# A change to a kernel

A Trainium2 kernel in raw Bass. Each change is traced through the code before it is run; then its result is given, and at the end why.

## The inputs

From the reference program:

~~~python
D_MODEL = 1024
BATCH = 1
SEQ = 256
DEPTH = 1
HEAD_DIM = 64
RWKV_HEADS = 8
RWKV_WIDTH = RWKV_HEADS * HEAD_DIM
MOBA_HEADS = 8
MOBA_WIDTH = MOBA_HEADS * HEAD_DIM
DECAY_LORA = 64
AAA_LORA = 64
GATE_LORA = 160
MOBA_BLOCK = 256
MOBA_TOPK = 3
Q_CHUNK = 64
ROT_DIM = HEAD_DIM // 4
ROPE_THETA = 500000.0
D_FF = 2816
CONV_WIDTH = 3
NORM_EPS = 1e-6
GN_EPS = 64e-5
N_BRANCH = 2
RWKV_IN = 3 * RWKV_WIDTH + DECAY_LORA + AAA_LORA + GATE_LORA
MOBA_IN = 3 * MOBA_WIDTH
GATE_IN = N_BRANCH * D_MODEL
IN_COLS = RWKV_IN + MOBA_IN + GATE_IN
DEPTH_2 = 2
CHUNK = 64
Q_BLOCK = 128
N_MIXERS = 2
N_HEADS = 16
D_ATT = N_HEADS * HEAD_DIM
SSM_GROUP = 16
D_SSM = D_MODEL
N_GROUPS = D_SSM // SSM_GROUP
STATE = 64
_FF_RAW = -(-8 * D_MODEL // 3)
D_FF_2 = -(-_FF_RAW // 256) * 256
N_FOX = (DEPTH_2 + 1) // 2
N_S5 = DEPTH_2 // 2
EPS = 1e-6
DT_MIN = 1e-3
DT_MAX = 1e-1
_drawn_inputs = setup_inputs
def setup_inputs(seed=0):
    out = dict(first_inputs(seed))
    for name, value in second_inputs(seed + 1).items():
        if name != "x":
            out[name + "_2"] = value
    return out
def setup_inputs(seed=0):
    import zlib
    import numpy as np
    out = dict(_drawn_inputs(seed))
    spreads = {}
    factors = {'w_decay_up': 5.408,
     'rwkv_ln_g': 5.681,
     'rwkv_ln_b': 4.033,
     'q_norm_g': 8.0,
     'k_norm_g': 8.0,
     'ffn_conv_b': 3.472,
     'fox_q_gain_2': 4.602,
     'fox_k_gain_2': 4.59,
     's5_lam_re_2': 8.0,
     's5_c_re_2': 2.684,
     's5_c_im_2': 2.681,
     'mix_post_gain_2': 2.981,
     'ffn_pre_gain_2': 2.71,
     'ffn_post_gain_2': 3.9}
    for name, (base, spread) in spreads.items():
        noise = np.random.default_rng([zlib.crc32(name.encode()), seed]).standard_normal(out[name].shape)
        drawn = base * np.exp(spread * noise) if base else spread * noise
        out[name] = jnp.asarray(drawn.astype(out[name].dtype))
    for name, factor in factors.items():
        out[name] = (out[name] * factor).astype(out[name].dtype)
    return out
~~~

## The kernel

This version passes the check below. Parts that the changes do not touch are left out, as marked.

~~~python
from contextlib import ExitStack
import numpy as np
import concourse.bass as bass
from concourse import mybir
ALU = mybir.AluOpType
ACT = mybir.ActivationFunctionType
F32 = mybir.dt.float32
F32R = mybir.dt.float32r
BF16 = mybir.dt.bfloat16
I32 = mybir.dt.int32
AX = mybir.AxisListType.X
P = 128
S = 256
D = 1024
# ... lines 15 to 17 left out
TAIL = 4
# ... lines 19 to 22 left out
def stream_plan():
# ... lines 24 to 31 left out
    plan += [("dn0", 22, 512), ("dn1", 22, 512)]
# ... lines 33 to 35 left out
    for l in range(2):
# ... lines 37 to 43 left out
        plan += [(f"{l}dn0", 22, 512), (f"{l}dn1", 22, 512)]
# ... lines 45 to 68 left out
    def done(self, sem, *event, by=1):
        n = self.counts[id(sem)] = self.counts.get(id(sem), 0) + by
        assert self.values.get(event, (sem, n)) == (sem, n), event
        self.values[event] = (sem, n)
        return sem
    def also(self, event, same_as):
        self.values[event] = self.values[same_as]
    def at(self, *event):
        return self.values[event]
# ... lines 78 to 81 left out
        self.done, self.also = marks.done, marks.also
    def at(self, *event):
        return None, 0
# ... lines 85 to 89 left out
    def wait_ge(self, sem, value):
        if self.seen.get(id(sem), 0) < value:
            self.eng.wait_ge(sem, value)
            self.seen[id(sem)] = value
# ... lines 94 to 100 left out
        self.name, self.free, self.held = name, (), False
# ... lines 102 to 104 left out
def slab_list():
    slabs = []
    for name, nk, w in stream_plan():
        if name == "sg0":
            slabs += [(f"sg{c}", kp, w) for h_ in range(2) for c in range(2) for kp in (2 * h_, 2 * h_ + 1)]
        elif name != "sg1":
            slabs += [(name, kp, w) for kp in range(nk // 2)]
    return slabs
SLABS = slab_list()
def order_of_work():
    order = []
    def emit(*piece):
        order.append(piece)
    wps = [Bank(("w", i)) for i in range(4)]
    tps = [Bank(("t", i)) for i in range(4)]
    at = {"load": 0, "split": 0, "use": 0, "piece": 0}
# ... lines 121 to 132 left out
    def load_next():
        if at["load"] < len(SLABS):
            emit("load", at["load"])
            at["load"] += 1
    def split_next():
        if at["split"] < len(SLABS):
# ... lines 139 to 145 left out
    def stream(name, nk, acts, after=None, banks=None):
        if banks is None:
# ... lines 148 to 150 left out
        def use(n, kp, j, sub, done):
            assert SLABS[n][0:2] == (name, kp), (SLABS[n], name, kp)
            k = 2 * kp + sub
            first, last = k == 0, k == nk - 1
            emit("product", name, n, k, j, banks[j].name, acts.name, acts.k0, first, last, done,
                 both_sides(acts.tok[k])[j], banks[j].free if first else ())
        def beside():
            for g in list(background):
                if next(g, g) is g:
                    background.remove(g)
        nkp = nk // 2
        whole_kp = nkp if after is None else nkp - TAIL
        for kp in range(whole_kp):
            n = at["use"]
            while at["split"] <= min(n + LOOK, len(SLABS) - 1):
# ... lines 166 to 177 left out
        if after is not None:
            assert not pending
            n0 = at["use"]
            while at["split"] < n0 + TAIL:
                split_next()
            for j in range(2):
                for m in range(TAIL):
# ... lines 185 to 196 left out
    def whole(gen):
        while True:
            try:
                next(gen)
            except StopIteration as e:
                return e.value
    def settle():
        while background:
            whole(background.pop(0))
# ... lines 206 to 220 left out
    def to_acts(src, ready, acts, nk, gain=None, k0=0, extra=(), kbs=None):
        for kb in kbs or range(nk // 2):
            b, p, k = bank(), new(), k0 + 2 * kb
            emit("to_acts", p, src, kb, acts.name, acts.k0 + k, gain and (gain[0], gain[1] + k), b.name, b.free,
                 [kb_of(ready[j], kb) for j in range(2)], extra)
            acts.tok[k] = acts.tok[k + 1] = ("lo_of", p, 1)
            if gain is not None:
                acts.tok[k] = ("lo_of", p, 0)
# ... lines 229 to 248 left out
        return tuple(e for part in ready for e in part) if isinstance(ready, list) else (ready,)
# ... lines 250 to 260 left out
    def take(dst, name, j, c0, w, func, b, extra=()):
        assert norm["tok"] is not None
        emit("take", dst, name, j, c0, w, func, b.name, norm["tok"], extra)
        b.free = (("take", name, j),)
    emit("eps")
# ... lines 266 to 298 left out
    def attention(kind, nh, qk_t, v_t, step, toks=None):
        ob = None
        toks = [] if toks is None else toks
# ... lines 302 to 327 left out
    for i, name in enumerate(("mq", "mk")):
        banks = whole(stream(name, 8, main))
# ... lines 330 to 341 left out
    banks = whole(stream("mv", 8, main))
# ... lines 343 to 352 left out
        done = ()
# ... lines 354 to 381 left out
        b.free = (("key_sqrt",),)
# ... lines 383 to 402 left out
    def rwkv_inputs():
        jobs = []
        def work():
            while jobs and next(jobs[0], jobs) is jobs:
                jobs.pop(0)
        last_z = []
        for name, dst, w, m0, then in (("wl", "lor", 288, 12, decay_prep), ("wk", "zk", 512, 4, key_prep),
                                       ("wr", "zr", 512, 0, None), ("wv", "zv", 512, 8, bonus_prep)):
            g = stream(name, 8, main)
# ... lines 412 to 415 left out
            banks = whole(g)
# ... lines 417 to 422 left out
            if then is not None:
# ... lines 424 to 434 left out
    def gate_groups():
        for g in range(4):
            banks = yield from stream(f"g{g}", 8, main)
# ... lines 438 to 452 left out
        b.free = (("key_tokens", name),)
# ... lines 454 to 488 left out
        b.free = (("U", c),)
# ... lines 490 to 503 left out
    def branch_b():
        for c in range(2):
            bb = yield from stream(f"bb{c}", 4, ybA)
# ... lines 507 to 513 left out
        b.free = (("y_centre", kb),)
# ... lines 515 to 519 left out
    b.free = (("y_sqrt",),)
# ... lines 521 to 524 left out
        b.free = (("y_scaled", kb),)
# ... lines 526 to 529 left out
    for c in range(2):
        ba = whole(stream(f"ba{c}", 4, ya))
# ... lines 532 to 535 left out
    def residual(stage, names, nk, acts, first, between=None):
# ... lines 537 to 539 left out
        banks = whole(stream(names[0], nk, acts))
        for j in range(2):
            add(0, j, banks)
        if between is not None:
            pending.append(between)
        whole(stream(names[1], nk, acts, {(0, TAIL - 1): lambda b_: add(1, 0, b_), (1, 1): lambda b_: first(),
                                          (1, TAIL - 1): lambda b_: add(1, 1, b_)}))
    x1 = [[(("x", f"wo{c}", j),) for c in range(2)] for j in range(2)]
    first, second = turnover(x1, "norm2_g", 0)
    residual("wo", ["wo0", "wo1"], 8, main, first)
# ... lines 550 to 555 left out
            held[u] = (bank(), bank())
            for part, b, dst, name, c0 in ((0, held[u][0], a_dst, a_name, ca), (1, held[u][1], b_dst, b_name, cb)):
                b.held = True
                emit("conv_T", i, u, part, dst, name, c0, b.name, b.free)
            if u == n - 1:
                at_free[0] = at_free[1] = (("conv_T", i, u, 0), ("conv_T", i, u, 1))
        def copy_a(u):
            b = held[u][0]
            emit("conv_a", i, u, b.name, aT_free[u])
            b.free, b.held = (("conv_a", i, u),), False
        def convolve(u):
            emit("convolve", i, u, cv_free[u])
            aT_free[u] = (("convolve", i, u),)
        def gate(u):
            b = held[u][1]
            emit("conv_gate", i, u, b.name)
            b.free, b.held = (("conv_gate", i, u),), False
        def low(u):
            emit("conv_lo", i, u)
            cv_free[u] = (("conv_lo", i, u),)
            k = 4 * i + 2 * u
            ffn.tok[k] = ffn.tok[k + 1] = ("conv_lo", i, u)
        stages = [across, copy_a, convolve, lambda u: emit("conv_gelu", i, u), gate, lambda u: emit("conv_hi", i, u), low]
        for step in range(len(stages) + n - 1):
            for u in range(n):
                if 0 <= step - u < len(stages):
                    stages[step - u](u)
            yield
    def take_group(dst, name, banks, extra):
        for j in range(2):
            take(dst, name, j, 0, 512, "Copy", banks[j], extra)
    for i in range(5):
        banks = whole(stream(f"ua{i}", 8, main, {(0, 0): lambda b_, f=second: f()} if i == 0 else None))
        take_group("at0", f"ua{i}", banks, at_free[0])
        banks = whole(stream(f"ub{i}", 8, main))
        settle()
        take_group("at1", f"ub{i}", banks, at_free[1])
        background.append(conv_tiles(i, 2, "at0", f"ua{i}", 0, "at1", f"ub{i}", 0))
    banks = whole(stream("ut", 8, main))
    take_group("at0", "ut", banks, at_free[0])
    settle()
    background.append(conv_tiles(5, 1, "at0", "ut", 0, "at0", "ut", 256))
    x2 = [[(("x", f"dn{c}", j),) for c in range(2)] for j in range(2)]
    x2_all = tuple(e for j in range(2) for c in range(2) for e in x2[j][c])
    first, second = turnover(x2, "mix_pre", 0, early=(0, 1))
    residual("dn", ["dn0", "dn1"], 22, ffn, first, lambda: to_acts("x", x2, main, 8, gain=("mix_pre", 0), kbs=[0, 1]))
    gains = [0]
    gain_free = [()]
    def postnorm(names, nk, acts, then=None, begun=None):
        i = gains[0]
# ... lines 606 to 622 stand in the diff
                emit("post_add", i, c, j)
        def half_way(banks):
            take_in(1, 0, banks)
            close(0)
# ... lines 627 to 635 stand in the diff
        return done, second
    def swiglu(l, second, then=None):
        ffn = Acts(f"f{l + 1}")
        sg_free = [(), ()]
        def groups(i, ready):
            to_acts(f"sg{i % 2}", ready, ffn, 4, k0=4 * i)
            sg_free[i % 2] = (ffn.tok[4 * i + 3],)
        for i in range(5):
            name, dst = f"{l}ug{i}", f"sg{i % 2}"
            banks = whole(stream(name, 8, main, {(0, 2): lambda b_: second()} if i == 0 else None))
            for j in range(2):
                take(dst, name, j, 0, 512, "Silu", banks[j], sg_free[i % 2])
            up = f"{l}uu{i}"
            banks = whole(stream(up, 8, main))
            for j in range(2):
                emit("gate_up", dst, name, up, j, 0, 512, banks[j].name)
                banks[j].free = (("gate_up", up, j),)
            pending.append(lambda i=i, up=up: groups(i, [("gate_up", up, j) for j in range(2)]))
        name = f"{l}ut"
        banks = whole(stream(name, 8, main))
        for j in range(2):
            take("sg1", name, j, 0, 256, "Silu", banks[j], sg_free[1])
            emit("gate_up", "sg1", name, name, j, 256, 256, banks[j].name)
            banks[j].free = (("gate_up", name, j),)
        to_acts("sg1", [("gate_up", name, j) for j in range(2)], ffn, 2, k0=20)
        return postnorm([f"{l}dn0", f"{l}dn1"], 22, ffn, then)
    emit("fox_start", x2_all)
    told = {}
    def forget_gates():
        for _ in range(4):
            yield
        emit("forget_split")
        yield
        b = bank()
        b.held = True
        emit("forget_mm", b.name, b.free, tuple(e for k in range(8) for e in both_sides(main.tok[k])))
        while norm["tok"] is None:
            yield
        emit("forget_row", b.name, norm["tok"])
        yield
        emit("forget_take", b.name)
        b.free, b.held = (("forget_take",),), False
        yield
        emit("forget", 0, None)
        yield
        emit("forget", 1, None)
        yield
        emit("forget", 2, None)
        yield
        emit("forget", 3, None)
# ... lines 686 to 693 left out
    for i, name in enumerate(("fq", "fk")):
        for c in range(2):
            banks = whole(stream(f"{name}{c}", 8, main, {(0, 0): lambda b_, f=second: f()} if name == "fq" and c == 0 else None))
# ... lines 697 to 700 left out
    b.free = (("forget_q",),)
# ... lines 702 to 718 left out
    for c in range(2):
        banks = whole(stream(f"fv{c}", 8, main))
# ... lines 721 to 723 left out
    def fox_gates():
        for c in range(2):
            banks = yield from stream(f"fg{c}", 8, main)
# ... lines 727 to 730 left out
    way_out = stream("fo0", 8, main)
# ... lines 732 to 751 left out
    fillers.append(fox_out())
    half = [0]
    def step4():
        half[0] += 1
        if half[0] % 3 == 0 or half[0] > 30:
            fill()
    fox_ready = tuple(qk_t) + (("forget_q",), ("forget_part", 2), ("chead",))
    attention("f", 16, fox_ready, tuple(("take", f"fv{c}", j) for c in range(2) for j in range(2)), step4, q_o)
    gated_heads(3)
    finish()
    next(way_out)
    to_acts("fq", gated_ready(3), main, 8, kbs=[3])
    x3, second = postnorm(["fo0", "fo1"], 8, main, ("ffn_pre", 0), way_out)
    x3_all = tuple(e for j in range(2) for c in range(2) for e in x3[j][c])
    emit("s5_loads", x3_all)
    def s5_tables():
        for i in range(5):
            emit("s5_columns", i, x3_all)
            yield
        emit("c_compact")
        yield
        for k in range(3):
            for i in range(3):
                emit("c_power", k, i)
                yield
        for i in range(4):
            b = bank()
            emit("a_rows", i, b.name, b.free)
            b.free = (("a_rows", i),)
            yield
        emit("s5_skip")
        for k in (2, 1, 0):
            for i in range(6):
                emit("b_power", k, i)
                yield
                if at["use"] < down_slab:
                    yield
        for g in range(4):
            for i in range(6):
                emit("s5_angle", g, i)
                if i % 2:
                    yield
        while at["use"] < sine_slab:
            yield
        for g in range(4):
            emit("s5_sines", g)
            yield
        while at["use"] < dead_slab:
            yield
        emit("c_zero")
        for k in range(3):
# ... lines 803 to 809 stand in the diff
    k_bank = [None]
    def local_weights():
        for p in range(5):
            if p < 4:
                b = bank()
                emit("b_turn", p, b.name, b.free)
                b.free = (("b_turned", p),)
            if p:
                if p % 2:
                    k_bank[0] = bank()
                    k_bank[0].held = True
                emit("k_build", p - 1, k_bank[0].name, k_bank[0].free)
                if p % 2 == 0:
                    emit("k_table", p // 2 - 1, k_bank[0].name)
                    k_bank[0].free = (("k_table", p // 2 - 1),)
                    k_bank[0].held = False
            yield
    us_ready = [[(("take", f"si{c}", j),) for c in range(2)] for j in range(2)]
    u_t = [[], []]
    si_banks = wps[2 * wpair[0]:2 * wpair[0] + 2]
    background.append(local_weights())
    banks = whole(stream("si0", 8, main, {(0, 2): lambda b_, f=second: f()}))
    for j in range(2):
        take("h", "si0", j, 0, 512, "Copy", banks[j])
    soon.append(lambda: u_t[0].extend(heads_T("h", "uT", 8, us_ready, kbs=[0, 1])))
    bu = {}
    def drive(m_):
        bs = [bank() for _ in range(4)]
        emit("drive", m_, [b.name for b in bs], [b.free for b in bs], tuple(u_t[m_]))
        for q in range(4):
            bu[4 * m_ + q] = bs[q]
            bs[q].held = True
    def turn(n):
        b = bu.pop(n)
        emit("s5_turn", n, b.name)
        b.free, b.held = (("turn_im", n),), False
    y_banks = [None, None]
    def near(m_, banks):
        y_banks[m_] = banks
        emit("s5_near", m_, [b.name for b in banks], [b.free for b in banks])
    def parts(kb):
        b = y_banks[kb // 2][kb % 2]
        emit("s5_parts", kb, b.name)
        b.free = (("s5_gelu", kb),)
        main.tok[2 * kb] = main.tok[2 * kb + 1] = ("s5_lo", kb)
    def split_to(n):
        while at["split"] < min(at["use"] + TAIL, n):
            split_next()
    g = stream("si1", 8, main)
    next(g)
    next(g)
# ... lines 861 to 873 left out
    banks = whole(g)
# ... lines 875 to 907 left out
    sg = [stream("sg0", 8, main, banks=si_banks)]
# ... lines 909 to 915 left out
    sg.append(stream("sg1", 8, main, banks=b2))
# ... lines 917 to 930 left out
        b.free = (("glu_y", kb),)
        main.tok[2 * kb] = main.tok[2 * kb + 1] = ("glu_lo", kb)
    sigmoids(0, whole(sg[0]))
# ... lines 934 to 936 left out
    sigmoids(1, whole(sg[1]))
# ... lines 938 to 946 left out
def place(nc, ctx):
# ... lines 948 to 954 left out
    t.x = sb("x", [P, 2, D])
    t.h = sb("h", [P, 2, D])
# ... lines 957 to 960 left out
    t.eps = sb("eps", [P, 4])
    t.st = sb("st", [P, 64])
    t.nt = sb("nt", [P, 4, 64])
    t.bank = {}
# ... lines 965 to 967 left out
    t.acts = {"a": (a_hi, a_lo)}
    with ExitStack() as s1:
# ... lines 970 to 987 left out
        t.mss = t.st[:, 8:40].rearrange("p (i j h) -> p i j h", i=2, j=2)
# ... lines 989 to 1019 left out
    def hidden(name, stack):
        t.acts[name] = (sb(name + "_hi", [P, 22, S], F32R, stack), sb(name + "_lo", [P, 22, S], F32R, stack))
    with ExitStack() as s3:
        hidden("f0", s3)
        t.at = [sb(f"at{i}", [P, 2, 512], F32, s3) for i in range(2)]
        t.aT = [sb(f"aT{i}", [P, 2, S], F32, s3) for i in range(2)]
        t.cv = [sb(f"cv{i}", [P, 2, S], F32, s3) for i in range(2)]
    t.gain = sb("gain0", [P, D])
    t.sqj = sb("sqj", [P, 512])
    with ExitStack() as s4:
        t.fq, t.fk, t.fv, t.fgt = (sb(name, [P, 2, D], F32, s4) for name in ("fq", "fk", "fv", "fgt"))
# ... lines 1031 to 1092 left out
def s5_unit(t, n):
# ... lines 1094 to 1096 left out
    tt = slice(16 * m_ + q, 16 * m_ + q + 13, 4)
    cosines, sines = (x[:, tt, :].unsqueeze(2).to_broadcast([P, 4, 2, 64]) for x in (t.ct, t.stb))
    return a, b, flat, cosines, sines, tt
def sync_program(eng, nc, t, s, m, A, out, order):
# ... lines 1101 to 1124 left out
    def load(n):
        name, kp, w = SLABS[n]
# ... lines 1127 to 1138 left out
    def load_gain(i, free):
        wait_all(free)
        fetch(t.gain[:, :], A["post"][i:i + 1, :].to_broadcast([P, D]), s.gain, "post_gain", i)
# ... lines 1142 to 1159 left out
def scalar_program(eng, nc, t, s, m, order):
    activate = nc.scalar.activation
# ... lines 1162 to 1170 left out
    def split(n):
        w = 2 * SLABS[n][2]
# ... lines 1173 to 1177 left out
    def to_acts(p, src, kb, acts, k, gain, b, freed, ready, extra):
        hi = t.acts[acts][0]
        act.wait_ge(*m.at("turned", p))
        wait_all(extra)
        if gain is None:
            activate(hi[:, k:k + 2, :], by2(t.bank[b][:, :]), ACT.Copy).then_inc(m.done(s.act_out, "hi_of", p, 1), 1)
            return
        for sub in range(2):
            activate(hi[:, k + sub, :], t.bank[b][:, sub * S:(sub + 1) * S], ACT.Copy, scale=vcol(t, gain[0], gain[1] + sub)).then_inc(
                m.done(s.act_out, "hi_of", p, sub), 1)
    @part
    def turn_side(p, j, kb, gname, g0, b, freed, ready):
        hi = t.acts["a"][0]
        act.wait_ge(*m.at("turned", p))
        for sub in range(2):
            k = 2 * kb + sub
            activate(hi[:, k, j * P:(j + 1) * P], t.bank[b][:, sub * P:(sub + 1) * P], ACT.Copy, scale=vcol(t, gname, g0 + k)).then_inc(
                m.done(s.act_out, "hi_of", p, sub), 1)
    @part
    def square_sum(r, j, waits):
        wait_all(waits)
        activate(t.h[:, j, :], t.x[:, j, :], ACT.Square, accum_out=t.st[:, j:j + 1]).then_inc(m.done(s.act_out, "square_sum", r, j), 1)
    @part
    def take(dst, name, j, c0, w, func, b, r, extra):
# ... lines 1202 to 1205 left out
        activate(t.dst[dst][:, j, c0:c0 + w], t.bank[b][:, 0:w], f, scale=t.st[:, 2 + j:3 + j]).then_inc(m.done(s.act_out, "take", name, j), 1)
# ... lines 1207 to 1225 left out
    def heads_T(p, src, dst, kb, gain, b, freed, ready, extra):
# ... lines 1227 to 1229 left out
        if dst == "uT":
            act.wait_ge(*m.at("grp", "0dn1", 1))
            activate(d.rearrange("p k (s j) -> p k s j", s=4), o3.rearrange("p k (j s) -> p k s j", s=4), ACT.Copy).then_inc(m.done(s.act_out, "heads_T", p), 1)
        elif gain is None:
            activate(d, o3, ACT.Copy).then_inc(m.done(s.act_out, "heads_T", p), 1)
        else:
            g = t.fgq[:, 0:1] if gain == "fgq" else vcol(t, "fox_g", 1)
            activate(d, o3, ACT.Copy, scale=g).then_inc(m.done(s.act_out, "heads_T", p), 1)
    @part
    def scored(kind, h_, b):
# ... lines 1240 to 1244 left out
        activate(prob[:, 0:P], t.bank[b][:, 0:P], ACT.Exp, bias=nb[:, 0:1], accum_out=rs[:, 0:1]).then_inc(m.done(s.act_out, "exp_0", kind, h_), 1)
        activate(prob[:, P:3 * P], t.bank[b][:, P:3 * P], ACT.Exp, bias=nb[:, 1:2], accum_out=rs[:, 1:2]).then_inc(
# ... lines 1247 to 1261 left out
    def lora_up(kb, banks, freed, z):
        for what, name in enumerate(("decay", "aaa", "gate")):
            for sub in range(2):
# ... lines 1265 to 1267 left out
                if what == 0:
                    activate(t.tm[:, i, :], o, ACT.Sigmoid, bias=vcol(t, "decay_bias", i)).then_inc(m.done(s.act_out, name, i), 1)
                elif what == 1:
                    activate(t.av[:, i, :], o, ACT.Sigmoid, bias=vcol(t, "aaa_bias", i)).then_inc(m.done(s.act_out, name, i), 1)
# ... lines 1272 to 1274 left out
    def decay_exp():
        act.wait_ge(*m.at("log_decay"))
        activate(t.Wn[:, :, :], t.Wp[:, :, 1:P + 1], ACT.Exp, scale=E05).then_inc(m.done(s.act_out, "Wn"), 1)
        act.wait_ge(*m.at("Wn"))
        activate(t.Wp[:, :, :], t.Wp[:, :, :], ACT.Exp, scale=-E05).then_inc(m.done(s.act_out, "Wp"), 1)
    @part
    def key_squares(z):
        wait_all(z)
        act.wait_ge(*m.at("cs", 3, 1))
        for i in range(4):
            activate(t.tm[:, i, :], t.zk[:, i, :], ACT.Square, scale=vcol(t, "k_k", i)).then_inc(m.done(s.act_out, "key_square", i), 1)
    @part
    def key_root(b, freed):
        act.wait_ge(*m.at("key_sums"))
        activate(t.r8[:, :], t.bank[b][0:8, 0:S], ACT.Sqrt).then_inc(m.done(s.act_out, "key_sqrt"), 1)
# ... lines 1290 to 1304 left out
        act.wait_ge(*m.at("left", c, l, g))
        if l == 5:
            activate(t.M1[64:P, 4 * g:4 * g + 4, 0:64], t.bank[b][64:P, 0:S].rearrange("p (h s) -> p h s", h=4), ACT.Copy).then_inc(
                m.done(s.act_out, "M1", c, l, g), 1)
            return
        activate(t.M1[:, 4 * g:4 * g + 4, :], by4(t.bank[b][:, :]), ACT.Copy).then_inc(m.done(s.act_out, "M1", c, l, g), 1)
    @part
    def right_side(c, banks, freed):
        for par in range(2):
            d = t.RU.rearrange("p (t a v) -> p t a v", t=4, a=2)[:, :, par, :]
            act.wait_ge(*m.at("right", c, par))
            activate(d, t.bank[banks[par]][:, 0:256].rearrange("p (t v) -> p t v", t=4), ACT.Copy).then_inc(m.done(s.act_out, "RU", c, par), 1)
    @part
    def solve(c, b, freed):
        act.wait_ge(*m.at("solve", c))
        activate(t.U, t.bank[b][:, :], ACT.Copy).then_inc(m.done(s.act_out, "U", c), 1)
    @part
    def rwkv_out(c, banks, freed):
        act.wait_ge(*m.at("rwkv_y", c))
        for u in range(2):
            r = slice(64 * u, 64 * u + 64)
            activate(t.Y[r, :, c * P:(c + 1) * P], t.bank[banks[u]][r, :].rearrange("p (t s) -> p t s", t=4), ACT.Copy).then_inc(
                m.done(s.act_out, "Y", c, u), 1)
    @part
    def y_square(kb):
        k2 = slice(2 * kb, 2 * kb + 2)
        act.wait_ge(*m.at("y_centre", kb))
        activate(t.Y2[:, k2, :], t.Y[:, k2, :], ACT.Square).then_inc(m.done(s.act_out, "y_square", kb), 1)
    @part
    def y_root(b, freed):
        act.wait_ge(*m.at("y_norms"))
        activate(t.r8[:, :], t.bank[b][0:8, 0:S], ACT.Sqrt, bias=t.eps[0:8, 1:2], scale=1.0 / 64).then_inc(m.done(s.act_out, "y_sqrt"), 1)
    @part
    def y_scale(kb, b, freed):
        act.wait_ge(*m.at("y", kb))
        act.wait_ge(*m.at("grp", "g3", 1))
        activate(t.acts["a"][0][:, 4 + 2 * kb:6 + 2 * kb, :], t.Y[:, 2 * kb:2 * kb + 2, :], ACT.Copy).then_inc(m.done(s.act_out, "y_hi", kb), 1)
    @part
    def conv_a(i, u, b, free):
        act.wait_ge(*m.at("conv_T", i, u, 0))
        wait_all(free)
        activate(t.aT[u][:, :, :], by2(t.bank[b][:, :]), ACT.Copy).then_inc(m.done(s.act_out, "conv_a", i, u), 1)
    @part
    def conv_gelu(i, u):
        act.wait_ge(*m.at("convolve", i, u))
        activate(t.cv[u][:, :, :], t.cv[u][:, :, :], ACT.Gelu).then_inc(m.done(s.act_out, "conv_gelu", i, u), 1)
    @part
    def conv_hi(i, u):
        k = 4 * i + 2 * u
        act.wait_ge(*m.at("conv_gate", i, u))
# ... lines 1355 to 1369 stand in the diff
        activate(t.wfh[:, :, :, :], t.wf[:, :, :].unsqueeze(2).to_broadcast([P, 8, 8, 16]), ACT.Copy).then_inc(m.done(s.act_out, "forget_wh"), 1)
    @part
    def forget_take(b):
        act.wait_ge(*m.at("forget_row"))
        activate(t.fc[:, 3, :], t.bank[b][0:16, S:2 * S], ACT.Copy).then_inc(m.done(s.act_out, "forget_root"), 1)
    @part
    def forget(i, b):
        f0, f1 = t.fc[:, 0, :], t.fc[:, 1, :]
        if i == 0:
            act.wait_ge(*m.at("forget_take"))
            activate(f0, f0, ACT.Identity, bias=vcol(t, "b_f", 0, 16)).then_inc(m.done(s.act_out, "forget_in"), 1)
        elif i == 1:
            act.wait_ge(*m.at("forget_abs"))
            activate(f1, f1, ACT.Exp, scale=-1.0).then_inc(m.done(s.act_out, "forget_exp"), 1)
        elif i == 2:
            act.wait_ge(*m.at("forget_exp"))
            act.wait_ge(*m.at("eps", 2))
            activate(f1, f1, ACT.Ln, bias=t.eps[0:16, 2:3]).then_inc(m.done(s.act_out, "forget_ln"), 1)
    @part
    def forget_q(b, freed):
        act.wait_ge(*m.at("forget_qT"))
        activate(t.cqt[:, :, :], t.bank[b][:, 0:32].rearrange("p (j h) -> p j h", j=2), ACT.Copy).then_inc(m.done(s.act_out, "forget_q"), 1)
    @part
    def s5_columns(i, x3):
        if i == 0:
            act.wait_ge(*m.at("con"))
            wait_all(x3)
            activate(t.pr[:, 0, :], vcols(t, "log_dt", 32), ACT.Exp).then_inc(m.done(s.act_out, "s5_dt"), 1)
            act.wait_ge(*m.at("s5_log_mag"))
            activate(t.pr[:, 1, :], t.pr[:, 9, :], ACT.Exp).then_inc(m.done(s.act_out, "s5_mag"), 1)
            activate(t.pr[:, 12, :], t.pr[:, 9, :], ACT.Exp, scale=4.0).then_inc(m.done(s.act_out, "s5_mag4"), 1)
        elif i == 2:
            act.wait_ge(*m.at("one_cos"))
            activate(t.pr[:, 14, :], t.pr[:, 10, :], ACT.Sin).then_inc(m.done(s.act_out, "cosine"), 1)
            act.wait_ge(*m.at("one_sin"))
            activate(t.pr[:, 15, :], t.pr[:, 9, :], ACT.Sin).then_inc(m.done(s.act_out, "sine"), 1)
    @part
    def c_compact():
        src = t.bt[1][:, :, :, :].rearrange("p k r g -> p (k r g)").rearrange("p (i r c) -> p i r c", i=32, r=2)
        act.wait_ge(*m.at("cz"))
        for g in range(2):
            rows, cols = slice(64 * g, 64 * g + 64), slice(16 * g, 16 * g + 16)
            activate(t.cc[0][rows, :, :, :], src[rows, :, :, cols], ACT.Copy).then_inc(m.done(s.act_out, "c_compact", g), 1)
    @part
    def a_rows(i, b, freed):
        act.wait_ge(*m.at("a_rows_mm", i))
        activate(t.bt[0][:, 2 * i:2 * i + 2, :, :], t.bank[b][:, :].rearrange("p (k r g) -> p k r g", k=2, r=2), ACT.Copy).then_inc(
            m.done(s.act_out, "a_rows", i), 1)
    @part
    def s5_sines(g):
# ... lines 1420 to 1425 left out
    def c_spread(k):
        act.wait_ge(*m.at("c_power", k))
        act.wait_ge(*m.at("slab", SLABS.index(("0dn1", 5, 512))))
# ... lines 1429 to 1453 left out
    def s5_parts(kb, b):
# ... lines 1455 to 1459 left out
        activate(t.acts["a"][0][:, 2 * kb:2 * kb + 2, :], y2, ACT.Copy).then_inc(m.done(s.act_out, "s5_hi", kb), 1)
# ... lines 1461 to 1465 left out
    def glu(kb, b, freed):
        act.wait_ge(*m.at("glu_y", kb))
        activate(t.acts["a"][0][:, 2 * kb:2 * kb + 2, :], t.uT[:, 2 * kb:2 * kb + 2, :], ACT.Copy).then_inc(m.done(s.act_out, "glu_hi", kb), 1)
# ... lines 1469 to 1471 left out
def vector_program(eng, nc, t, s, m, order):
    V = nc.vector
# ... lines 1474 to 1482 left out
    def after_last():
        dve.wait_ge(*m.last(s.dve_out))
    def rsqrt(dst, src, n, scale, add, *event):
        mm_, xh, tt = t.nt[:, 0, 0:n], t.nt[:, 1, 0:n], t.nt[:, 2, 0:n]
        y = t.nt[:, 3, 0:n]
        V.tensor_scalar(mm_, src, scale, add, ALU.mult, ALU.add).then_inc(m.done(s.dve_out, "rsqrt_m", *event), 1)
        V.tensor_scalar(xh, src, scale * 0.5, add * 0.5, ALU.mult, ALU.add).then_inc(m.done(s.dve_out, "rsqrt_half", *event), 1)
        dve.wait_ge(*m.at("rsqrt_m", *event))
        V.tensor_scalar(tt.bitcast(I32), mm_.bitcast(I32), 1, None, ALU.logical_shift_right).then_inc(m.done(s.dve_out, "rsqrt_bits", *event), 1)
        dve.wait_ge(*m.at("rsqrt_bits", *event))
        V.tensor_scalar(y.bitcast(I32), tt.bitcast(I32), -1.0, float(RSQ), ALU.mult, ALU.add).then_inc(m.done(s.dve_out, "rsqrt_y", *event), 1)
        for i in range(3):
            after_last()
            V.tensor_tensor(tt, y, y, ALU.mult).then_inc(m.done(s.dve_out, "rsqrt_square", i, *event), 1)
            after_last()
            V.tensor_tensor(tt, tt, xh, ALU.mult).then_inc(m.done(s.dve_out, "rsqrt_xy", i, *event), 1)
            after_last()
            V.scalar_tensor_tensor(dst if i == 2 else y, tt, 1.5, y, ALU.subtract, ALU.mult).then_inc(
                m.done(s.dve_out, *(event if i == 2 else ("rsqrt_step", i, *event))), 1)
    @part
    def split(n):
        w = 2 * SLABS[n][2]
# ... lines 1505 to 1508 left out
    def to_acts(p, src, kb, acts, k, gain, b, freed, ready, extra):
        hi, lo = t.acts[acts]
        if gain is None:
# ... lines 1512 to 1520 left out
    def turn_side(p, j, kb, gname, g0, b, freed, ready):
        hi, lo = t.acts["a"]
# ... lines 1523 to 1528 left out
    def root(r):
        for j in range(2):
            dve.wait_ge(*m.at("square_sum", r, j))
        rsqrt(t.st[:, 2:4], t.st[:, 0:2], 2, 1.0 / D, 1e-6, "root", r)
# ... lines 1533 to 1568 left out
    def head_roots(kind):
        dve.wait_ge(*m.at("head_sums", kind, 1, 0 if kind == "m" else 1, 1))
        if kind == "m":
            rsqrt(t.mrs[:, :], t.st[:, 8:40], 32, 1.0 / 64, 1e-6, "head_roots", "m")
        else:
            rsqrt(t.frr[:, :], t.fss[:, :], 64, 1.0 / 64, 1e-6, "head_roots", "f")
# ... lines 1575 to 1615 left out
    def heads_out(kind, q, ob):
# ... lines 1617 to 1620 left out
        V.reciprocal(r4, r4).then_inc(m.done(s.dve_out, "sums_inv", kind, q), 1)
# ... lines 1622 to 1637 left out
    def decay_scan(z):
        wait_all(z)
        V.memset(t.cs[:, :, 0:1], 0.0).then_inc(m.done(s.dve_out, "cs0"), 1)
        one = t.eps[:, 2:3].to_broadcast([P, P])
        dve.wait_ge(*m.at("decay", 3))
        dve.wait_ge(*m.at("eps", 2))
# ... lines 1644 to 1648 left out
    def decay_exp():
# ... lines 1650 to 1653 left out
        V.reciprocal(t.fac[:, 0, :], t.Wp[:, 1:8:2, 0]).then_inc(m.done(s.dve_out, "fac0"), 1)
# ... lines 1655 to 1657 left out
    def key_root(b, freed):
# ... lines 1659 to 1661 left out
        V.reciprocal(t.r8[:, :], t.r8[:, :]).then_inc(m.done(s.dve_out, "key_unit"), 1)
# ... lines 1663 to 1763 left out
    def y_root(b, freed):
        dve.wait_ge(*m.at("y_sqrt"))
        V.reciprocal(t.r8[:, :], t.r8[:, :]).then_inc(m.done(s.dve_out, "y_root"), 1)
# ... lines 1767 to 1769 left out
        dve.wait_ge(*m.at("y_spread", kb))
        dve.wait_ge(*m.at("y_gain", kb))
        V.tensor_tensor(y2, y2, by2(t.bank[b][:, :]), ALU.mult).then_inc(m.done(s.dve_out, "y_scaled", kb), 1)
        dve.wait_ge(*m.at("out_bias", 2 * kb + 1))
        after_last()
        V.tensor_tensor(y2, y2, t.bon[:, 2 * kb:2 * kb + 2, :], ALU.add).then_inc(m.done(s.dve_out, "y", kb), 1)
    @part
    def y_low(kb):
        hi, lo = t.acts["a"]
        k2 = slice(4 + 2 * kb, 6 + 2 * kb)
        dve.wait_ge(*m.at("y_hi", kb))
        V.tensor_tensor(lo[:, k2, :], t.Y[:, 2 * kb:2 * kb + 2, :], hi[:, k2, :].bitcast(F32), ALU.subtract).then_inc(
            m.done(s.dve_out, "y_low", kb), 1)
    @part
    def branch_a(c, j, b):
        d, t2 = t.h[:, j, c * 512:(c + 1) * 512], t.ua[2 * c + j]
        dve.wait_ge(*m.at("grp", f"ba{c}", j))
        dve.wait_ge(*m.at("take", f"g{c}", j))
        V.tensor_tensor(t2, t.bank[b][:, :], t.gates[:, j, c * 512:(c + 1) * 512], ALU.mult).then_inc(m.done(s.dve_out, "branch_a", c, j), 1)
        dve.wait_ge(*m.at("branch_b", c, j))
        after_last()
        V.tensor_tensor(d, d, t2, ALU.add).then_inc(m.done(s.dve_out, "branches", c, j), 1)
    @part
    def add_residual(name, c, j, b):
        xs = t.x[:, j, c * 512:(c + 1) * 512]
        dve.wait_ge(*m.at("grp", name, j))
        V.tensor_tensor(xs, xs, t.bank[b][:, :], ALU.add).then_inc(m.done(s.dve_out, "x", name, j), 1)
    @part
    def convolve(i, u, cvfree):
        dve.wait_ge(*m.at("conv_a", i, u))
        wait_all(cvfree)
        for sub in range(2):
            k = 4 * i + 2 * u + sub
            a_, c_ = t.aT[u][:, sub, :], t.cv[u][:, sub, :]
            w0, w1, w2, bi = (vcol(t, n_, k) for n_ in ("conv_w0", "conv_w1", "conv_w2", "conv_b"))
            V.tensor_scalar(c_, a_, w2, bi, ALU.mult, ALU.add).then_inc(m.done(s.dve_out, "tap_2", i, u, sub), 1)
            after_last()
            V.scalar_tensor_tensor(c_[:, 1:S], a_[:, 0:S - 1], w1, c_[:, 1:S], ALU.mult, ALU.add).then_inc(m.done(s.dve_out, "tap_1", i, u, sub), 1)
            after_last()
            event = ("convolve", i, u) if sub else ("convolve_0", i, u)
            V.scalar_tensor_tensor(c_[:, 2:S], a_[:, 0:S - 2], w0, c_[:, 2:S], ALU.mult, ALU.add).then_inc(m.done(s.dve_out, *event), 1)
    @part
    def conv_gate(i, u, b):
        dve.wait_ge(*m.at("conv_gelu", i, u))
        dve.wait_ge(*m.at("conv_T", i, u, 1))
        V.tensor_tensor(t.cv[u][:, :, :], t.cv[u][:, :, :], by2(t.bank[b][:, :]), ALU.mult).then_inc(m.done(s.dve_out, "conv_gate", i, u), 1)
    @part
    def conv_lo(i, u):
        hi, lo = t.acts["f0"]
        k = 4 * i + 2 * u
        dve.wait_ge(*m.at("conv_hi", i, u))
# ... lines 1821 to 1841 stand in the diff
        dve.wait_ge(*m.at("post_root", i, j))
        dve.wait_ge(*m.at("post_times", i, c, j))
        V.scalar_tensor_tensor(xs, hs, t.st[:, 46 + j:47 + j], xs, ALU.mult, ALU.add).then_inc(m.done(s.dve_out, "post", i, c, j), 1)
    @part
    def gate_up(dst, name, up, j, c0, w, b):
        d = t.dst[dst][:, j, 0:w]
        dve.wait_ge(*m.at("grp", up, j))
        dve.wait_ge(*m.at("take", name, j))
        V.scalar_tensor_tensor(d, t.bank[b][:, c0:c0 + w], t.st[:, 2 + j:3 + j], d, ALU.mult, ALU.mult).then_inc(
            m.done(s.dve_out, "gate_up", up, j), 1)
    @part
    def fox_start(x2):
        wait_all(x2)
        V.tensor_scalar(t.fgq[:, :], vcol(t, "fox_g", 0), 0.125, None, ALU.mult).then_inc(m.done(s.dve_out, "fgq"), 1)
    f0, f1, f2, f3 = (t.fc[:, i, :] for i in range(4))
    @part
    def forget_split():
        dve.wait_ge(*m.at("forget_wh"))
        V.tensor_tensor(t.wfl[:, :, :, :], t.wf[:, :, :].unsqueeze(2).to_broadcast([P, 8, 8, 16]), t.wfh[:, :, :, :].bitcast(F32), ALU.subtract).then_inc(m.done(s.dve_out, "forget_wl"), 1)
    @part
    def forget_take(b):
        dve.wait_ge(*m.at("forget_mm"))
        dve.wait_ge(*m.at("forget_root"))
        V.tensor_tensor(f0, t.bank[b][0:16, 0:S], f3, ALU.mult).then_inc(m.done(s.dve_out, "forget_take"), 1)
    @part
    def forget(i, b):
        if i == 0:
            dve.wait_ge(*m.at("forget_in"))
            V.scalar_tensor_tensor(f1, f0, -1.0, f0, ALU.mult, ALU.max).then_inc(m.done(s.dve_out, "forget_abs"), 1)
        elif i == 2:
            dve.wait_ge(*m.at("forget_in"))
            V.tensor_scalar(f0, f0, 0.0, None, ALU.min).then_inc(m.done(s.dve_out, "forget_min"), 1)
        elif i == 3:
            dve.wait_ge(*m.at("forget_ln"))
            dve.wait_ge(*m.at("forget_min"))
            V.tensor_tensor(f0, f0, f1, ALU.subtract).then_inc(m.done(s.dve_out, "log_forget"), 1)
        elif i == 4:
            dve.wait_ge(*m.at("log_forget"))
            V.tensor_tensor_scan(f2, t.eps[0:16, 2:3].to_broadcast([16, S]), f0, 0.0, ALU.mult, ALU.add).then_inc(
                m.done(s.dve_out, "forget_sums"), 1)
            after_last()
            V.tensor_scalar(f3, f2, -1.0, None, ALU.mult).then_inc(m.done(s.dve_out, "forget_rest", -1), 1)
    @part
    def forget_part(i):
        dve.wait_ge(*m.at("forget_rest", i - 1))
        dve.wait_ge(*m.at("cparts0"))
        V.tensor_copy(t.cparts[32 * i:32 * i + 16, :], f3).then_inc(m.done(s.dve_out, "forget_part", i), 1)
    @part
    def forget_rest(i):
        dve.wait_ge(*m.at("forget_part", i))
# ... lines 1892 to 1902 left out
    def s5_columns(i, x3):
# ... lines 1904 to 1932 left out
        elif i == 3:
# ... lines 1934 to 1944 left out
            V.reciprocal(den, den).then_inc(m.done(s.dve_out, "inv_den"), 1)
# ... lines 1946 to 1998 left out
    def c_power3():
# ... lines 2000 to 2003 left out
        dve.wait_ge(*m.at("grp", "0dn1", 1))
# ... lines 2005 to 2065 left out
    def s5_parts(kb, b):
        hi, lo = t.acts["a"]
# ... lines 2068 to 2071 left out
    def glu(kb, b, freed):
        hi, lo = t.acts["a"]
# ... lines 2074 to 2082 left out
def gpsimd_program(eng, nc, t, s, m, order):
# ... lines 2084 to 2093 left out
    def eps():
        for i, v in enumerate((1e-6, 64e-5, 1.0, 0.0)):
            G.memset(t.eps[:, i:i + 1], v).then_inc(m.done(s.pool_out, "eps", i), 1)
# ... lines 2097 to 2182 left out
    def c_zero():
        pool.wait_ge(*m.at("slab", SLABS.index(("0dn1", 5, 512))))
# ... lines 2185 to 2191 left out
    def c_power3():
        pool.wait_ge(*m.at("grp", "0dn1", 1))
# ... lines 2194 to 2199 left out
        for i in range(2):
            first = t.rd[i].rearrange("p (k r j) -> p (k r) j", k=4, r=2)[:, :, 0:1]
            pool.wait_ge(*m.last(s.pool_out))
            G.memset(first, 0.0).then_inc(m.done(s.pool_out, "decay_zero", i), 1)
    @part
    def s5_angle(g, i):
        c, st = t.ct[:, 8 * g:8 * g + 8, :], t.stb[:, 8 * g:8 * g + 8, :]
        if i == 0:
            pool.wait_ge(*m.at("b_power", 0))
            G.tensor_tensor(st, wide(t.pr[:, 13, 8 * g:8 * g + 8], 64), const(t, "iota", 64).unsqueeze(1).to_broadcast([P, 8, 64]),
                            ALU.mult).then_inc(m.done(s.pool_out, "angle", g), 1)
        elif i == 1:
            pool.wait_ge(*m.at("angle_round", g))
            G.tensor_tensor(st, st, c, ALU.subtract).then_inc(m.done(s.pool_out, "angle_rest", g), 1)
# ... lines 2214 to 2237 left out
def tensor_program(eng, nc, t, s, m, order):
# ... lines 2239 to 2250 left out
    def product(name, n, k, j, b, acts, k0, first, last, done, ready, freed):
        w, sub = SLABS[n][2], k % 2
        wh, wl = (a[:, sub * w:(sub + 1) * w] for a in (t.whi[n % NH], t.wlo[n % NR]))
        xh, xl = (a[:, k0 + k, j * P:(j + 1) * P] for a in t.acts[acts])
# ... lines 2255 to 2258 left out
        T.matmul(o, xh, wh, start=first, stop=False)
        T.matmul(o, xl, wh, start=False, stop=False)
        mm = T.matmul(o, xh, wl, start=False, stop=last)
# ... lines 2262 to 2276 left out
    def to_acts(p, src, kb, acts, k, gain, b, freed, ready, extra):
# ... lines 2278 to 2290 left out
    def scores(kind, i, banks, freed, ready):
# ... lines 2292 to 2294 left out
        for j in range(2):
            for u in range(2):
                wait_all(freed[u])
                r, nk = slice(64 * u, 64 * u + 64), P * (j + 1)
                T.matmul(t.bank[banks[u]][:, P * j:P * j + nk], qT[r, i, j * P:(j + 1) * P], kT[r, i, 0:nk], start=j == 0, stop=False)
        for u in range(2):
            o, h_ = t.bank[banks[u]], 2 * i + u
            if kind == "f":
                for j in range(2):
                    nk = P * (j + 1)
                    T.matmul(o[:, P * j:P * j + nk], t.chead[0:96, h_:h_ + 1].to_broadcast([96, P]), t.cparts[0:96, 0:nk], start=False, stop=False)
# ... lines 2306 to 2544 left out
    def forget_mm(b, freed, ready):
# ... lines 2546 to 2548 left out
        o, (ah, al) = t.bank[b][:, 0:S], t.acts["a"]
# ... lines 2550 to 2556 left out
    def forget_row(b, r):
        pe.wait_ge(*m.at("root", r))
        for j in range(2):
            mm = T.matmul(t.bank[b][0:16, S + j * P:S + (j + 1) * P], t.st[:, 2 + j:3 + j].to_broadcast([P, 16]), t.con[:, 0:P], start=True, stop=True)
# ... lines 2561 to 2661 left out
        self.pe_sums, self.pe_side = make("pe_sums"), make("pe_side")
        self.act_hi, self.act_out = make("act_hi"), make("act_out")
        self.dve_lo, self.dve_out = make("dve_lo"), make("dve_out")
# ... lines 2665 to 2723 left out
def arrays_of(inputs):
    I = {k: np.asarray(v) for k, v in inputs.items()}
# ... lines 2726 to 2796 left out
    for name, nk, w in stream_plan():
        a = src[name]
        assert a.shape == (nk * P, w), (name, a.shape)
        out["w_" + name] = a.reshape(nk // 2, 2, P, w).transpose(0, 2, 1, 3).reshape(nk // 2, P, 2 * w)
    return {k: np.ascontiguousarray(v) for k, v in out.items()}
def kernel(**inputs):
# ... lines 2803 to 2807 left out
    out = nc.dram_tensor("out_x", (S, D), F32, kind="ExternalOutput").ap()
    program(nc, A, out)
    r = run_bass_kernel_spmd(nc, [{"in_" + k: a for k, a in arrays.items()}], core_ids=[0])
    return r.results[0]["out_x"].reshape(1, S, D)
~~~

## The check

Each version is built for the chip and then run in the instruction-level simulator with its race detector on. The run must end, and the outputs must be finite and agree with the reference within bounds. A version can fail by a data race, a semaphore race, a deadlock, NaN or inf, wrong values, a read of memory that it has not written, or a refusal by the build. The simulator fills memory that was never written with NaN and refuses most reads of bytes that still belong to an earlier tile. The race detector takes semaphore waits and drains, with what follows from them, as order. Queue order serves between TensorE's matmuls and transposes, except in the row-tile case below; on another engine it does not order a compute instruction's write after an earlier compute instruction's read, whatever the distance. It also counts as data races, when nothing orders them, two engines on one PSUM bank and 32-partition quadrant, reads included; two matmuls from different row tiles of one tiling mode into one bank and quadrant; and two Pool instructions in which different Q7 cores both read or both write the same 16 partitions, the cores being counted from each operand's start partition. A wait on an engine's compute instruction covers its earlier compute instructions. Most reads of SBUF or PSUM bytes last written under another tensor's name are refused, padding included.

## Change 1, to the kernel above

~~~diff
--- before.py
+++ after.py
@@ -606,17 +606,11 @@
         gains[0] += 1
         emit("load_gain", i, gain_free[0])
         done = [[(("post", i, c, j),) for c in range(2)] for j in range(2)]
-        def take_in(c, j, banks, between=None):
+        def take_in(c, j, banks):
             b = banks[j]
-            if between is None:
-                emit("post_square", i, names[c], c, j, b.name, False)
-                emit("post_times", i, names[c], c, j, b.name, True)
-                b.free = (("post_times", i, c, j),)
-            else:
-                emit("post_times", i, names[c], c, j, b.name, False)
-                between()
-                emit("post_square", i, names[c], c, j, b.name, True)
-                b.free = (("post_square", i, c, j),)
+            emit("post_square", i, names[c], c, j, b.name)
+            emit("post_times", i, names[c], c, j, b.name)
+            b.free = (("post_times", i, c, j),)
         def close(j):
             emit("post_root", i, j)
             for c in range(2):
@@ -627,9 +621,11 @@
         banks = whole(begun or stream(names[0], nk, acts))
         for j in range(2):
             take_in(0, j, banks)
+        for j in range(2):
+            emit("post_bias", i, j)
         first, second = turnover(done, *then) if then is not None else (lambda: None, None)
-        banks = whole(stream(names[1], nk, acts, {(0, TAIL - 1): half_way}))
-        take_in(1, 1, banks, first)
+        banks = whole(stream(names[1], nk, acts, {(0, TAIL - 1): half_way, (1, 2): lambda b_: first()}))
+        take_in(1, 1, banks)
         close(1)
         gain_free[0] = tuple(("post_times", i, c, j) for c in range(2) for j in range(2))
         norm["h"] = tuple(("post", i, c, j) for c in range(2) for j in range(2))
@@ -803,7 +799,7 @@
             emit("c_spread", k)
             yield
     down_slab = SLABS.index(("0dn0", 0, 512))
-    sine_slab, dead_slab = down_slab + 14, SLABS.index(("0dn1", 6, 512)) + 1
+    sine_slab, dead_slab = down_slab + 3, SLABS.index(("0dn1", 6, 512)) + 1
     background.append(s5_tables())
     x4, second = swiglu(0, second, ("mix_pre", 8))
     settle()
@@ -1355,15 +1351,24 @@
         activate(t.acts["f0"][0][:, k:k + 2, :], t.cv[u][:, :, :], ACT.Copy).then_inc(m.done(s.act_out, "conv_hi", i, u), 1)
     last_square = []
     @part
-    def post_square(i, name, c, j, b, after_times):
+    def post_square(i, name, c, j, b):
         act.wait_ge(*m.at("grp", name, j))
         if last_square:
             act.wait_ge(*m.at(*last_square[-1]))
-        if after_times:
-            act.wait_ge(*m.at("post_times", i, c, j))
         activate(t.sqj[:, :], t.bank[b][:, :], ACT.Square, accum_out=t.st[:, 40 + 2 * j + c:41 + 2 * j + c]).then_inc(
             m.done(s.act_out, "post_square", i, c, j), 1)
         last_square[:] = [("post_square", i, c, j)]
+    @part
+    def post_bias(i, j):
+        if j == 0:
+            act.wait_ge(*m.at("eps", 3))
+            activate(t.st[:, 54:55], t.eps[:, 0:1], ACT.Sqrt, bias=t.eps[:, 0:1], scale=1.0).then_inc(m.done(s.act_out, "root_table", i), 1)
+    @part
+    def post_root(i, j):
+        act.wait_ge(*m.at("post_square", i, 1, j))
+        act.wait_ge(*m.at("post_bias", i, j))
+        activate(t.st[:, 48 + j:49 + j], t.st[:, 41 + 2 * j:42 + 2 * j], ACT.Sqrt, bias=t.st[:, 50 + j:51 + j], scale=1.0 / D).then_inc(
+            m.done(s.act_out, "post_sqrt", i, j), 1)
     @part
     def forget_split():
         act.wait_ge(*m.at("wf"))
@@ -1821,21 +1826,30 @@
         V.tensor_tensor(lo[:, k:k + 2, :], t.cv[u][:, :, :], hi[:, k:k + 2, :].bitcast(F32), ALU.subtract).then_inc(
             m.done(s.dve_out, "conv_lo", i, u), 1)
     @part
-    def post_times(i, name, c, j, b, after_square):
+    def post_times(i, name, c, j, b):
         cols = slice(c * 512, (c + 1) * 512)
         dve.wait_ge(*m.at("grp", name, j))
         dve.wait_ge(*m.at("post_gain", i))
-        if after_square:
-            dve.wait_ge(*m.at("post_square", i, c, j))
+        dve.wait_ge(*m.at("post_square", i, c, j))
         V.tensor_tensor(t.h[:, j, cols], t.bank[b][:, :], t.gain[:, cols], ALU.mult).then_inc(m.done(s.dve_out, "post_times", i, c, j), 1)
     @part
+    def post_bias(i, j):
+        dve.wait_ge(*m.at("post_square", i, 0, j))
+        V.tensor_scalar(t.st[:, 50 + j:51 + j], t.st[:, 40 + 2 * j:41 + 2 * j], 1.0 / D, 1e-6, ALU.mult, ALU.add).then_inc(
+            m.done(s.dve_out, "post_bias", i, j), 1)
+    @part
     def post_root(i, j):
-        a = t.st[:, 44 + j:45 + j]
-        for c in range(2):
-            dve.wait_ge(*m.at("post_square", i, c, j))
+        a, xh, y, tt = (t.st[:, c + j:c + j + 1] for c in (44, 52, 48, 56))
+        dve.wait_ge(*m.at("post_square", i, 1, j))
         V.tensor_tensor(a, t.st[:, 40 + 2 * j:41 + 2 * j], t.st[:, 41 + 2 * j:42 + 2 * j], ALU.add).then_inc(m.done(s.dve_out, "post_sum", i, j), 1)
-        after_last()
-        rsqrt(t.st[:, 46 + j:47 + j], a, 1, 1.0 / D, 1e-6, "post_root", i, j)
+        dve.wait_ge(*m.at("post_sum", i, j))
+        V.tensor_scalar(xh, a, -0.5 / D, -0.5e-6, ALU.mult, ALU.add).then_inc(m.done(s.dve_out, "post_half", i, j), 1)
+        dve.wait_ge(*m.at("post_sqrt", i, j))
+        V.reciprocal(y, y).then_inc(m.done(s.dve_out, "post_guess", i, j), 1)
+        dve.wait_ge(*m.at("post_guess", i, j))
+        V.scalar_tensor_tensor(tt, y, y, xh, ALU.mult, ALU.mult).then_inc(m.done(s.dve_out, "post_error", i, j), 1)
+        dve.wait_ge(*m.at("post_error", i, j))
+        V.scalar_tensor_tensor(t.st[:, 46 + j:47 + j], tt, 1.5, y, ALU.add, ALU.mult).then_inc(m.done(s.dve_out, "post_root", i, j), 1)
     @part
     def post_add(i, c, j):
         hs, xs = t.h[:, j, c * 512:(c + 1) * 512], t.x[:, j, c * 512:(c + 1) * 512]
~~~

### Trace

**1. The diff by hunk.**
- Order, `take_in`: the `between` form goes. Square then times always, and `b.free` is `post_times`.
- Order, `postnorm`: new `post_bias` pieces for j=0,1 after the first stream. `first()` moves from inside the last `take_in` to callback `(1, 2)` of the second stream.
- `sine_slab`: `down_slab + 14` becomes `+ 3`.
- ACT: `post_square` loses `after_times`. New `post_bias` writes st column 54; new `post_root` writes 48+j. All on `act_out`.
- DVE: `post_times` always waits for the square. New `post_bias` writes 50+j. `post_root` uses 44, 52, 48, 56 and 46 (+j) in place of `rsqrt` and `t.nt`. All on `dve_out`.

**2. Columns and initial values.** `t.st` is `[P, 64]`, and the highest new index is 57. Printed users are 0:4, 8:40 and 40:48, so columns 48 to 57 meet none of them; users in left-out lines cannot be judged. Who writes each byte before its first read?
- 50+j: DVE `post_bias`, and ACT waits for it.
- 48+j: ACT `post_sqrt`, and DVE waits for it.
- 52+j, 56+j: DVE, then a wait on `post_error` (it also covers the earlier `post_half`).
- 54: never read.
- `t.eps[:, 0:1]`: Pool memsets; the wait on `("eps", 3)` covers index 0.

Closed.

**3. Arithmetic.** `post_bias` gives s0/D + 1e-6. `post_sqrt` gives sqrt(s1/D + that), the root of m. The Trainium skill's ScalarE page gives func(scale·in + bias), which matches. `V.reciprocal(y, y)` makes y about m^-1/2. `xh` is -0.5·(s0+s1)/D - 0.5e-6 = -0.5m. `(y·y)·xh` is -0.5·m·y². The last line gives `(tt + 1.5)·y`, a Newton step with the right sign. The ScalarE page warns of a loose sqrt budget but measured at most 58 ULP, and the step squares that error. Operands are fp32 [P,1] in SBUF starting in one quadrant; pointer scalars are legal. Values close.

**4. Waits within one stage, i=0, j=0.** Order:
- ACT: `post_square(0,0,0)`, `post_square(0,0,1)`, `root_table`, then `post_square(0,1,0)`, then `post_sqrt(0,0)`.
- DVE: the two `post_times`, two `post_bias`, `post_times(0,1,0)`, then `post_sum`, `post_half`, `post_guess`, `post_error`, `post_root`, then both `post_add`.

Does ACT read its accumulator too soon? `act.wait_ge(*m.at("post_square", i, 1, j))` stands before `post_sqrt`, although both are on ACT. On DVE, `post_sum` to `post_half`, `post_guess` to `post_error` and `post_error` to `post_root` each have a wait. `post_guess` works in place on ACT's y after `post_sqrt`. `post_add` still waits for `post_root`. Closed.

**5. Can `post_root` deadlock, being one piece on two engines?** The ACT half waits for `post_square(i,1,j)` and `post_bias(i,j)`, both emitted earlier. The DVE half waits for the ACT half. ACT does not wait for the DVE half inside this piece. No cycle.

**6. Reuse at the next i.**
- DVE writes 50+j after ACT's earlier `post_sqrt` read it: DVE already waited for that `post_sqrt` before `post_guess`.
- ACT overwrites 48+j: its wait for `post_bias(i,j)` covers every earlier DVE instruction, including the previous `post_root` that read y.
- DVE overwrites 44+j and 52+j: its earlier self waits on `post_error` and `post_root` cover the readers.
- DVE overwrites 56+j: `post_add` waited for `post_root(i-1,j)`, its last reader.
- ACT overwrites 40 to 43: DVE read them in `post_bias` and `post_sum`; the following norm's work on x depends on `post` events, later on DVE. The lines of `turnover` that hand over those events are left out, but the `done` list holds them.
- 54 at i and i+1: DVE waited for `post_sqrt(i)`, later on ACT than `root_table(i)`, and ACT then follows DVE through the next norm. Ordered.

**7. PSUM.** Could ACT and DVE meet on one bank? `post_square` waits for `grp`, and `post_times` now always waits for `post_square(i,c,j)`. The next PE writer waits for `b.free`, which is `post_times`, and so follows the square. `half_way` reads bank j=0 while PE fills bank j=1, as separate banks. `sqj` is kept by the `last_square` wait. Closed.

**8. `first()` at `(1, 2)`.** `half_way` at `(0, 3)` has already emitted `post_root(i,0)` and `post_add(i,c,0)`, so side 0 of x is in the order before `first()`. Could the side-0 work need group j=1? DVE's and ACT's pieces for side 0 precede `take_in(1, 1)` in their queues, and side 0's residual needs only `grp(names[1], 0)`. PE stops at the side-0 transposes, which wait for DVE, then issues the product of m=3. No cycle.

**9. Overwriting acts still being read.** For fo1 the acts are `main`, 8 k's, so `whole_kp` is 4-4 = 0 and all products are in the tail. After `(1, 2)`, the product of m=3 (k=6,7) remains and reads columns 128:256. `turn_side` for j=0 writes `j * P:(j + 1) * P`, columns 0:128. Products of j=0 read those columns, but are earlier on PE, and ACT's wait on `turned` covers them. Does a token changed by `first()` mislead m=3? The printed `residual("wo", ...)` has the same `main`, nk=8, a `turnover` without `early`, and puts `first()` at `(1, 1)`; its m=2 and m=3 follow it, a superset of the products here. For 0dn1 the acts are `f1`, which `first()` does not write.

**10. `t.h`.** `square_sum` for j=0 writes `t.h[:, 0, :]`, which `post_add` reads. Its waits are to include those of `done[0]`, the `post` events of side 0. `post_times(i,1,1)` writes side 1. Disjoint. `norm["h"]` is set after `first()` in both versions.

**11. Last layer.** With `then` None, `first` is `lambda: None`; the callback does nothing. Closed.

**12. `sine_slab`.** 0dn0 has 11 slabs, so the gate moves from 0dn1's kp 3 to 0dn0's kp 3. The generator emits all `s5_angle` pieces before the gate, so sines still follow their angles, and `ct` and `stb` were already written by the angles. `c_zero` stays behind `dead_slab`, 11+6+1 = `down_slab` + 18, so the waits on `("0dn1", 5)` keep their place. The body of `s5_sines` is left out.

**13. Weighing.** No fault follows from the printed lines. The riskiest new access is ACT's write of 48+j for `post_sqrt`, closed by `act.wait_ge(*m.at("post_bias", i, j))`. Next is the earlier `first()`, closed by the column split in step 9. What remains open is the left-out use of st columns 48 to 57 and the unseen `turnover`. The forecast is that the version passes.

Verdict before the run: it passes the check (chance of passing: 85 in 100).

### Result

The version passed the check.

## Why change 1 passed

A near version failed with a data race:

~~~text
PsumBankConflict: PSUM bank conflict (core 0): DVE READ(wps0) and the earlier Activation READ(wps0) both use PSUM bank 0, partitions 0-31, and nothing orders them: the earlier instruction is Activation instruction #467 and engine DVE is only synchronized with Activation instructions through #466.
Prior Instruction I-1692 : ACT Activation wait:S[pe_sums]>=200 out=[dt.float32@sqj_set:[[512, 128], [1, 512]], dt.float32@st_set+40:[[64, 128], [1, 1]]] in=[dt.float32@wps0_set:[[512, 128], [1, 512]], 0, 1, 0] func=ActivationFunctionType.Square  update:S[act_out]++1
[cut]
~~~

From that version to this one:

~~~diff
--- before.py
+++ after.py
@@ -611,5 +611,5 @@
             emit("post_square", i, names[c], c, j, b.name)
             emit("post_times", i, names[c], c, j, b.name)
-            b.free = (("post_square", i, c, j), ("post_times", i, c, j))
+            b.free = (("post_times", i, c, j),)
         def close(j):
             emit("post_root", i, j)
@@ -1831,4 +1831,5 @@
         dve.wait_ge(*m.at("grp", name, j))
         dve.wait_ge(*m.at("post_gain", i))
+        dve.wait_ge(*m.at("post_square", i, c, j))
         V.tensor_tensor(t.h[:, j, cols], t.bank[b][:, :], t.gain[:, cols], ALU.mult).then_inc(m.done(s.dve_out, "post_times", i, c, j), 1)
     @part
~~~

The easiest place to break is the pair `post_square` (ACT) and `post_times` (DVE): both wait for the same `grp` and read the same PSUM bank. The change removes the two-way ordering of the earlier kernel, where `after_square` made DVE wait, or `after_times` made ACT wait. It keeps one order, by the unconditional `dve.wait_ge(*m.at("post_square", i, c, j))`.

The near version lacks that line in `post_times`. Its message names the pair's engines: a DVE read of `wps0`, likely `post_times`, against the ACT Square with `accum_out` at `st_set+40`, which is c=0, j=0 of `post_square`. DVE was synchronized with ACT only through #466, while the Square is #467. The added wait supplies exactly that missing step.

The deciding rule is in the check and the PSUM page: two engines on one bank and quadrant conflict, reads against reads included. On trn2 the page reports the same collision as a hardware error with wrong data for the readers; the near version was not run on a chip.

With the wait in place, `b.free = (("post_times", i, c, j),)` is enough, since `post_times` follows the square. The new ACT write of column 48+j is also ordered: `act.wait_ge(*m.at("post_bias", i, j))` covers the earlier DVE readers. These passes are simulator results only.

The trace in hindsight. The forecast was right. Step 7 decided it: the wait on `post_square` in `post_times`, with `post_times` freeing the bank.

Step 2 is false on column 52+j: "52+j, 56+j: DVE, then a wait on `post_error`". Column 52+j is read by `post_error` itself, so its guard is the earlier wait on `post_guess`, which follows `post_half` on DVE. Only 56+j is guarded by the wait on `post_error`. The conclusion stands.

Steps 2, 6, 8, 9, 10 and 12 leaned partly on left-out lines of `turnover`, `stream` or `s5_sines`, or on unseen users of `st`. The pass settles, for the simulator, the open doubts about columns 48 to 57 and the earlier `first()`.

To carry over. When a change fixes the order of two engines that both read one PSUM bank, check that the later reader waits for the earlier one's event, reads included, before trusting a bank-free list that names only the later reader.
